# A change to a kernel

A Trainium2 kernel in raw Bass. Each change is traced through the code before it is run; then its result is given, and at the end why.

## The inputs

From the reference program:

~~~python
D_MODEL = 1024
BATCH = 1
SEQ = 256
DEPTH = 1
D_FF = 2816
F_GROUPS = 4
F_GROUP_CH = 128
F_WIDTH = F_GROUPS * F_GROUP_CH
DA_HEADS = 4
DA_HEAD_DIM = 64
DA_V_DIM = 2 * DA_HEAD_DIM
QK_WIDTH = DA_HEADS * 2 * DA_HEAD_DIM
V_WIDTH = DA_HEADS * DA_V_DIM
GATE_WIDTH = 2 * D_MODEL
IN_WIDTH = F_WIDTH + 2 * QK_WIDTH + V_WIDTH + GATE_WIDTH
REL_BUCKETS = 32
REL_MAX_DIST = 128
Q_BLOCK = 128
NORM_EPS = 1e-6
SUBLN_EPS = 1e-5
DEPTH_2 = 2
CHUNK = 64
N_A_LAYERS = DEPTH_2 // 2
N_B_LAYERS = DEPTH_2 - N_A_LAYERS
A_WIDTH = 2 * D_MODEL
A_GROUP_LEN = 128
A_HEAD_CH = 128
A_HEADS = A_WIDTH // A_HEAD_CH
B_HEAD_DIM = 64
B_HEADS = D_MODEL // B_HEAD_DIM
B_WIDTH = B_HEADS * B_HEAD_DIM
B_PREV_CHUNKS = 8
B_BAND = (B_PREV_CHUNKS + 1) * CHUNK
B_LEFT_PAD = B_PREV_CHUNKS * CHUNK
REL_CLIP = 256
N_REL = 2 * REL_CLIP + 1
EPS = 1e-6
NEG_INF = -1e30
_drawn_inputs = setup_inputs
def setup_inputs(seed=0):
    out = dict(first_inputs(seed))
    for name, value in second_inputs(seed + 1).items():
        if name != "x":
            out[name + "_2"] = value
    return out
def setup_inputs(seed=0):
    import zlib
    import numpy as np
    out = dict(_drawn_inputs(seed))
    spreads = {}
    factors = {'ffn1_norm': 4.879,
     'mix_norm': 2.947,
     'lambda_k1': 8.0,
     'lambda_q2': 8.0,
     'subln_g': 7.006,
     'ffn2_norm': 6.946,
     'a_norm_g_2': 3.753,
     'a_ln_g_2': 8.0,
     'a_ln_b_2': 8.0,
     'kv_norm_g_2': 8.0,
     'b_norm_g_2': 8.0,
     'final_norm_g_2': 2.843}
    for name, (base, spread) in spreads.items():
        noise = np.random.default_rng([zlib.crc32(name.encode()), seed]).standard_normal(out[name].shape)
        drawn = base * np.exp(spread * noise) if base else spread * noise
        out[name] = __import__('jax').numpy.asarray(drawn.astype(out[name].dtype))
    for name, factor in factors.items():
        out[name] = (out[name] * factor).astype(out[name].dtype)
    return out
~~~

## The kernel

This version passes the check below. Parts that the changes do not touch are left out, as marked.

~~~python
from contextlib import ExitStack
import numpy as np
import concourse.bass as bass
from concourse import mybir
from concourse.alu_op_type import AluOpType as ALU
P = 128
TOK = 256
NT = TOK // P
D = 1024
KD = D // P
BC = 256
FF = 2816
NF = FF // BC
# ... lines 14 to 43 left out
NTH = {b: n for n, b in enumerate(BLOCKS)}
NB = len(BLOCKS)
NRAW, NHL = 4, 4
# ... lines 47 to 55 left out
RS_COL = {("norm", g, t): (32 + 2 * g + t, 1) for g in (0, 1) for t in range(NT)}
RS_COL |= {("head", 0): (74, 4), ("head", 1): (74, 4)}
RS_COL |= {("norm", 2, t): (36 + t, 1) for t in range(NT)} | {("pair", t): (38 + 2 * t, 2) for t in range(NT)}
RS_COL |= {("ln",): (72, 2)}
RS_COL |= {("norm", g, t): (32 + 2 * g + t, 1) for g in (5, 7) for t in range(NT)}
RS_ORDER = list(RS_COL)
GAINS = ["ffn1_norm", "mix_norm", "ffn2_norm", "final_norm", "a_norm_g_2", "kv_norm_g_2", "b_norm_g_2",
         "final_norm_g_2"]
def rows_done(g, t, half=1):
    return 2 * UNITS.index((g, t)) + half + 1
def squares_done(g, t):
    return 2 * [u for u in UNITS if u[0] != 6].index((g, t)) + 2
SEMS = {
    "hi": "hi parts of weight blocks", "lo": "lo parts of weight blocks", "used": "weight blocks multiplied",
    "x_in0": "x of token tile 0 loaded", "x_in1": "x of token tile 1 loaded",
# ... lines 71 to 77 stand in the diff
    "silu": "first gate (bank G) -> SA", "act_b": "second gate (bank U) -> SB", "h": "h in SBUF",
    "warm": "tables loaded ahead", "hh": "hi part of h", "hl": "lo part of h", "hT": "h of token-major blocks transposed",
    "yab_f": "Fourier half of a yab block multiplied", "gated_f": "Fourier branch gated", "gated_o": "attention branch gated",
    "bias_pos": "positions, bucket table and steps loaded", "bias_rel": "steps of bias_prepare",
    "bias_sign": "ScalarE's signs of key - query - step", "bias_prod": "its products of them with head 3's rises",
    "bias_dve": "VectorE's sums (3 heads a step)", "bias_acc": "GpSimd's additions for head 3",
    "bias_out": "heads 0 and 1 -> SBUF",
    "lam": "VectorE's steps of lambda", "lam_act": "exponentials of lambda",
    "m_q": "Q -> SBUF", "m_k": "K -> SBUF", "m_v": "V -> SBUF", "m_uf": "Fourier input -> SBUF",
    "m_s": "score banks", "m_add": "bias added", "m_max": "row maxima", "m_neg": "negated maxima",
    "m_exp": "exponentials", "m_rcp": "1 / row sums", "m_c2": "lambda / row sum", "m_t2": "second softmax scaled",
    "m_attn": "attention rows", "m_pT_ps": "attention transposed", "m_pT": "and in SBUF", "m_pv": "attention * V",
    "m_on": "o -> SBUF", "m_sq": "o squared", "m_ssq": "sums of o squared", "m_onn": "o normalised (4 a step)",
    "m_oT": "o transposed", "m_oT_hi": "its hi part", "m_oT_lo": "its lo part",
    "m_t1_ps": "channel DFT", "m_t1a": "token tile 0 of it in SBUF", "m_t1b": "token tile 1",
    "m_ft_ps": "token DFT", "m_ft_hi": "its hi part", "m_ft_lo": "its lo part",
    "a_xg": "half rows of X times the final norm's gain", "a_pair": "steps of the two norms' variances",
    "a_v": "v after gelu", "a_bn": "its statistics by 256", "a_mv": "its mean and variance (a token tile each)",
    "a_mu": "its negated mean", "a_zero": "W_s^T masked part",
    "a_par0": "LayerNorm parameters loaded, even blocks", "a_par1": "odd blocks", "a_ws": "W_s loaded", "a_wt_ps": "W_s transposed",
    "a_wt": "and in SBUF (2 parts)", "a_vg": "(v - mean) * gain (2 tiles)", "a_vs": "v after LayerNorm (2 tiles)",
# ... lines 99 to 105 left out
def build(nc, T, out):
# ... lines 107 to 109 left out
    with ctx:
        KB = 1024
        cursor = [-(-nc.sbuf_base // 64) * 64]
        def at(name, cols, dt, offset):
# ... lines 114 to 118 left out
        def sb(name, cols, dt=f32):
            return at(name, cols, dt, region(4 * cols))
        RAW = [sb(f"raw{s}", KD * BC) for s in range(NRAW)]
        HI = [sb(f"hi{s}", KD * BC, f32r) for s in range(NHL)]
        LO = [sb(f"lo{s}", KD * BC, f32r) for s in range(NHL)]
        X = sb("residual", NT * D)
        XN = sb("xn", NT * D)
# ... lines 126 to 128 left out
        GAIN = [sb("gain0", D), sb("gain1", D)]
# ... lines 130 to 132 left out
        IDENT = sb("ident", P)
        ST = sb("stats", 112)
# ... lines 135 to 144 left out
        UF = at("ufT", 512, f32, a0 + 16 * KB)
# ... lines 146 to 159 left out
        WS = at("ws", 2 * P, f32, a0 + 6 * KB)
# ... lines 161 to 165 left out
        PTB = at("probsT", 4 * 3 * P, f32, a0 + 16 * KB)
# ... lines 167 to 170 left out
        G, U, M, R = [ctx.enter_context(nc.psum_tensor(n, [P, 512], f32)) for n in ("pG", "pU", "pM", "pR")]
        ACC = [ctx.enter_context(nc.psum_tensor(f"pAcc{i}", [P, 512], f32)) for i in range(4)]
        XBANK, XBANK_M, XBANK_B = (G, U, M, R), (G, U, R, ACC[0]), (ACC[2], ACC[3], R, ACC[0])
        S = {n: ctx.enter_context(nc.semaphore("s_" + n)) for n in SEMS}
# ... lines 175 to 193 left out
        def load_block(sp, n):
            ph, kind, i = BLOCKS[n]
            s = n % NRAW
            if n >= NRAW:
                sp.wait_ge(S["lo"], n - NRAW + 1)
            if kind == "yab":
                dst = v3(RAW[s][:, :], KD)
                sp.dma_start(dst[:, 0:4, :], cols_of(T["w_fourier_out"][0], i)).then_inc(full[s], 16)
                sp.dma_start(dst[:, 4:8, :], cols_of(T["w_attn_out"][0], i)).then_inc(full[s], 16)
            elif (ph, kind) in ROWS:
                dst = RAW[s][:, :].rearrange("p (r c) -> p r c", r=2)
                sp.dma_start(dst, rows_of(ROWS[ph, kind], i)).then_inc(full[s], 16)
            else:
                w, j = COLS[ph, kind]
                sp.dma_start(v3(RAW[s][:, :], KD), cols_of(w, j + i)).then_inc(full[s], 16)
        def hi(act, n):
            if n < NB:
                act.wait_ge(full[n % NRAW], LANDED[n])
                if n >= NHL:
                    act.wait_ge(S["used"], n - NHL + 1)
                act.activation(HI[n % NHL][:, :], RAW[n % NRAW][:, :], ACT.Copy).then_inc(S["hi"], 1)
# ... lines 215 to 226 left out
        def load_gain(sp, n):
            w = T[GAINS[n]]
            w = w if len(w.shape) == 1 else w[0]
            if n > 1:
                sp.wait_ge(S["xn"], rows_done(n - 2, 1))
            sp.dma_start(GAIN[n % 2][:, :], w.partition_broadcast(P)).then_inc(S[f"gain{n % 2}"], 16)
        def to_features(pe, n, bank, x, k0=0, nk=KD, half_way=0):
            wh, wl = v3(HI[n % NHL][:, :], KD), v3(LO[n % NHL][:, :], KD)
            for f in range(2):
                o = bank[:, f * TOK:(f + 1) * TOK]
                for k in range(nk):
                    if half_way and f == 0 and k == nk // 2:
                        pe.wait_ge(S["xt_lo"], half_way)
                    xh, xl = (v3(x[c][:, :], nk)[:, k, :] for c in range(2))
# ... lines 241 to 243 left out
                    end = pe.matmul(o, wl[:, k0 + k, f * P:(f + 1) * P], xh, start=False, stop=(k == nk - 1))
            return end
        def to_tokens(pe, n, bank, x, tiles=range(NT), half_way=0, ks=range(KD)):
            wh, wl = v3(HI[n % NHL][:, :], KD), v3(LO[n % NHL][:, :], KD)
            for t in tiles:
                o = bank[:, t * BC:(t + 1) * BC]
                for k in ks:
                    if half_way and k == KD // 2:
                        pe.wait_ge(S["xt_lo"], half_way)
                    xh, xl = (v3(x[c][:, :], KD)[:, k, t * P:(t + 1) * P] for c in range(2))
                    pe.matmul(o, xh, wh[:, k, :], start=(k == 0), stop=False)
                    pe.matmul(o, xh, wl[:, k, :], start=False, stop=False)
                    end = pe.matmul(o, xl, wh[:, k, :], start=False, stop=(k == KD - 1))
            return end
        CONTRACT = {"ffn1": "down", "gates": "wout", "ffn2": "down", "gmlp": "aout", "chunk": "bout"}
        COUNT = {"ffn1": NF, "gates": 4, "ffn2": NF, "gmlp": 8, "chunk": 4}
        def h_parts(ph, i):
            if ph == "chunk":
                return HH2[i % 2], HL2[i % 2]
            return (HH_LAST, HL_LAST) if i == COUNT[ph] - 1 else (HH, HL)
        def contract_part(pe, ph, i, t, halves=(0, 1)):
            n = NTH[ph, CONTRACT[ph], i]
            wh, wl = (w[n % NHL][:, :].rearrange("p (r c) -> p r c", r=2) for w in (HI, LO))
            xh, xl = h_parts(ph, i)
            for r in range(2):
                hh, hl = (h[:, r * TOK + t * P:r * TOK + (t + 1) * P] for h in (xh, xl))
                for m, (a, w) in enumerate(((hh, wh), (hh, wl), (hl, wh))):
# ... lines 271 to 276 stand in the diff
            pe.wait_ge(S["hl"], H0[ph] + i + 1)
        def contract(pe, ph, i):
            contract_ready(pe, ph, i)
            contract_part(pe, ph, i, 0)
            contract_part(pe, ph, i, 1).then_inc(S["used"], 1)
        def contract_last(pe, ph, q=None):
            a, b = COUNT[ph] - 2, COUNT[ph] - 1
            contract_ready(pe, ph, a)
            contract_part(pe, ph, a, 0)
            contract_ready(pe, ph, b)
            contract_part(pe, ph, b, 0, (0,)).then_inc(S["acc_end"], 1)
            contract_part(pe, ph, b, 0, (1,)).then_inc(S["acc_end"], 1)
            contract_part(pe, ph, a, 1).then_inc(S["used"], 1)
            contract_part(pe, ph, b, 1, (0,)).then_inc(S["acc_end"], 1)
            if q is not None:
                transposes(pe, q, 0)
            contract_part(pe, ph, b, 1, (1,)).then_inc(S["used"], 1)
        def xt_bank(q, b):
            return (XBANK_B if q == 5 else XBANK_M if q in (1, 4) else XBANK)[b]
        def transposes(pe, q, t):
            g = q if q < 3 else q + 1
            for half in range(2):
                b = 2 * t + half
                pe.wait_ge(S["xn"], rows_done(g, t, half))
                for k in range(4):
                    c = t * D + (4 * half + k) * P
                    end = pe.transpose(xt_bank(q, b)[:, k * P:(k + 1) * P], XN[:, c:c + P], IDENT[:, :])
                end.then_inc(S["xt_ps"], 1)
        def pe_ffn(pe, ph, q, after=None):
            for i in range(NF):
# ... lines 307 to 311 left out
                if i == 0 and ph == "ffn1":
                    pe.wait_ge(S["xt_lo"], 4 * q + 3)
                    to_features(pe, n, G, XT, half_way=4 * q + 4).then_inc(S["used"], 1)
                    pe.wait_ge(S["lo"], n + 2)
                    to_features(pe, n + 1, U, XT).then_inc(S["used"], 1)
                elif i == 0:
                    pe.wait_ge(S["silu"], H0[ph])
                    pe.wait_ge(S["xt_lo"], 4 * q + 1)
# ... lines 320 to 324 left out
                    pe.wait_ge(S["xt_lo"], 4 * q + 3)
                    to_tokens(pe, n, G, XT, (1,), half_way=4 * q + 4).then_inc(S["used"], 1)
                    to_tokens(pe, n + 1, U, XT, (1,)).then_inc(S["used"], 1)
                else:
                    pe.wait_ge(S["silu"], H0[ph] + i)
                    to_features(pe, n, G, XT).then_inc(S["used"], 1)
                    pe.wait_ge(S["lo"], n + 2)
                    pe.wait_ge(S["h"], H0[ph] + i)
                    if i == 1 and ph != "ffn1":
                        for r in range(2):
                            for t in range(NT):
                                end = pe.transpose(M[:, r * TOK + t * P:r * TOK + (t + 1) * P],
                                                   H[:, t * BC + r * P:t * BC + (r + 1) * P], IDENT[:, :])
                        end.then_inc(S["hT"], 1)
                    to_features(pe, n + 1, U, XT).then_inc(S["used"], 1)
# ... lines 340 to 342 left out
        def m_scores(pe, j):
# ... lines 344 to 349 left out
            for h in range(2):
                for s in range(2):
                    r = slice(s * DH, (s + 1) * DH)
                    for qt in range(NT):
                        end = pe.matmul(ACC[2 * h + s][:, qt * TOK:(qt + 1) * TOK],
                                        QT1[r, h * TOK + qt * P:h * TOK + (qt + 1) * P],
                                        KT1[r, h * TOK:(h + 1) * TOK], start=True, stop=True)
                    end.then_inc(S["m_s"], 1)
        def m_dft1(pe, j):
# ... lines 359 to 361 left out
            for t, bank in enumerate((M, R)):
                for g in range(2):
                    end = pe.matmul(bank[:, g * 256:(g + 1) * 256], UF[:, g * TOK + t * P:g * TOK + (t + 1) * P],
                                    CC[:, :], start=True, stop=True)
            end.then_inc(S["m_t1_ps"], 1)
        def m_dft2(pe, j):
            pe.wait_ge(S["m_t1a"], j + 1)
            pe.wait_ge(S["m_t1b"], j + 1)
            for g in range(2):
                for n in range(4):
                    t, c = n // 2, n % 2
                    end = pe.matmul(R[:, g * TOK:(g + 1) * TOK],
                                    (SA, SB)[t][:, g * 256 + c * P:g * 256 + (c + 1) * P],
                                    CS[:, (2 * t + c) * TOK:(2 * t + c + 1) * TOK], start=(n == 0), stop=(n == 3))
            end.then_inc(S["m_ft_ps"], 1)
        def m_pT(pe, j):
            for h in range(2):
                pe.wait_ge(S["m_attn"], 4 * j + 2 * h + 2)
                for qt in range(NT):
                    for kt in range(2):
                        end = pe.transpose(ACC[h][:, kt * TOK + qt * P:kt * TOK + (qt + 1) * P],
                                           XN[:, (2 * h + qt) * 512 + kt * P:(2 * h + qt) * 512 + (kt + 1) * P],
                                           IDENT[:, :])
                end.then_inc(S["m_pT_ps"], 1)
        PVB, OTB = (U, ACC[2]), (ACC[3], ACC[3])
        def m_pv(pe, j):
            pe.wait_ge(S["m_pT"], 2 * j + 2)
            pe.wait_ge(S["m_k"], 2)
            for qt in range(NT):
                for h in range(2):
                    for kt in range(2):
                        end = pe.matmul(PVB[j][:, (2 * qt + h) * P:(2 * qt + h + 1) * P],
# ... lines 394 to 396 left out
        def m_oT(pe, j):
# ... lines 398 to 400 left out
            for qt in range(NT):
                for h in range(2):
                    end = pe.transpose(OTB[j][:, h * TOK + qt * P:h * TOK + (qt + 1) * P],
# ... lines 404 to 482 left out
        def pe_gmlp(pe):
# ... lines 484 to 504 left out
            def w_s_transposed(i):
# ... lines 506 to 508 left out
                for h in range(2):
                    end = pe.transpose(R[:, h * P:(h + 1) * P], WS[:, h * P:(h + 1) * P], IDENT[:, :])
                end.then_inc(S["a_wt_ps"], 1)
            def mix(i):
# ... lines 513 to 516 left out
                for h in range(2):
                    for g in range(NT):
                        end = pe.matmul(M[:, h * TOK + g * P:h * TOK + (g + 1) * P],
# ... lines 520 to 542 left out
        def b_scores(pe, i):
# ... lines 544 to 556 left out
            tile1(G, 1, 2).then_inc(S["b_s"], 1)
# ... lines 558 to 561 left out
            tile1(U, 1, 3).then_inc(S["b_s"], 1)
            tile0(2).then_inc(S["b_s"], 1)
        def b_pT(pe, i):
            pe.wait_ge(S["b_p"], 2 * (i + 1))
            for bank in PT_ORDER[i]:
                if bank is R:
                    for h in range(4):
                        end = pe.transpose(R[:, h * P:(h + 1) * P], XN[:, D + h * P:D + (h + 1) * P], IDENT[:, :])
                else:
# ... lines 571 to 574 left out
                    for c in range(2):
                        h = c + 2 * (bank is U)
                        for kt in range(2):
                            end = pe.transpose(bank[:, (2 * c + kt) * P:(2 * c + kt + 1) * P],
                                               XN[:, h * TOK + kt * P:h * TOK + (kt + 1) * P], IDENT[:, :])
                end.then_inc(S["b_pT_ps"], 1)
        def b_pv(pe, i):
# ... lines 582 to 585 left out
            for h in range(4):
                o = PVB2[i][(h % 2) * DH:(h % 2 + 1) * DH, (h // 2) * TOK:(h // 2 + 1) * TOK]
                pe.matmul(o, v[:, h * DH:(h + 1) * DH], PTB[:, 3 * h * P:(3 * h + 2) * P], start=True, stop=False,
                          skip_group_check=True)
                end = pe.matmul(o[:, P:TOK], v[:, BC + h * DH:BC + (h + 1) * DH], PTB[:, (3 * h + 2) * P:(3 * h + 3) * P],
                                start=False, stop=True, skip_group_check=True)
            end.then_inc(S["b_pv"], 1)
        def pe_chunk(pe):
            def project(kind, i, bank, x):
                n = NTH["chunk", kind, i]
                pe.wait_ge(S["lo"], n + 1)
                (to_tokens if kind == "v" else to_features)(pe, n, bank, x).then_inc(S["used"], 1)
            n = NTH["chunk", "v", 0]
            pe.wait_ge(S["lo"], n + 1)
            pe.wait_ge(S["xt_lo"], 16 + 1)
# ... lines 601 to 605 left out
            pe.wait_ge(S["xt_lo"], 16 + 3)
            to_tokens(pe, n, M, XK, (1,), half_way=16 + 4).then_inc(S["used"], 1)
            to_tokens(pe, n + 1, ACC[1], XK, (1,)).then_inc(S["used"], 1)
# ... lines 609 to 611 left out
            pe.wait_ge(S["xt_lo"], 24)
# ... lines 613 to 640 left out
            project("k", 3, G, XK)
# ... lines 642 to 645 left out
            project("q", 3, U, XT)
# ... lines 647 to 652 left out
            b_pT(pe, 3)
            contract_ready(pe, "chunk", 2)
            contract_part(pe, "chunk", 2, 0)
            pe.wait_ge(S["b_sz"], 4)
            b_pv(pe, 3)
            contract_part(pe, "chunk", 2, 1).then_inc(S["used"], 1)
            contract_ready(pe, "chunk", 3)
# ... lines 660 to 666 stand in the diff
            act.activation(SA[:, :] if (t, c) == (1, 0) else XN[:, half_row(t, c)], X[:, half_row(t, c)], ACT.Square,
                           scale=D ** -0.5,
                           accum_out=ST[:, 4 * g + 2 * t + c:4 * g + 2 * t + c + 1]).then_inc(S["ssq"], 1)
        def variance(dve, g, t):
            dve.wait_ge(S["ssq"], squares_done(g, t))
            c = RS_COL["norm", g, t][0]
            k = 4 * g + 2 * t
            dve.tensor_scalar(ST[:, c:c + 1], ST[:, k:k + 1], ST[:, k + 1:k + 2], 1e-6, ALU.add,
                              ALU.add).then_inc(S["var"], 1)
        def power(pool, what):
            c, w = RS_COL[what]
            pool.wait_ge(S["var"], RS_ORDER.index(what) + 1)
            pool.tensor_tensor(ST[:, c:c + w], ST[:, c:c + w], HALF[:, 0:w], ALU.pow).then_inc(S["rsqrt"], 1)
        def rows(dve, g, t, dst, rstd_of=None):
            what = ("norm", g if rstd_of is None else rstd_of, t)
            c = RS_COL[what][0]
            dve.wait_ge(S["rsqrt"], RS_ORDER.index(what) + 1)
            dve.wait_ge(S[f"gain{g % 2}"], 16 * (g // 2 + 1))
            for n in range(2):
                dve.scalar_tensor_tensor(out=dst[:, half_row(t, n)], in0=X[:, half_row(t, n)], scalar=ST[:, c:c + 1],
                                         in1=GAIN[g % 2][:, n * 512:(n + 1) * 512], op0=ALU.mult,
                                         op1=ALU.mult).then_inc(S["xn"], 1)
        def add_acc(dve, t, c, scale):
            dve.scalar_tensor_tensor(out=X[:, half_row(t, c)], in0=ACC[2 * t + c][:, :], scalar=scale,
                                     in1=X[:, half_row(t, c)], op0=ALU.mult, op1=ALU.add).then_inc(S["res"], 1)
        def xt_dst(x, b):
            t, half = b // 2, b % 2
            return v3(x[:, :], KD)[:, 4 * half:4 * half + 4, t * P:(t + 1) * P]
        def xt_hi(act, q, x, b):
            act.wait_ge(S["xt_ps"], 4 * q + b + 1)
            act.activation(xt_dst(x[0], b), v3(xt_bank(q, b)[:, :], 4), ACT.Copy).then_inc(S["xt_hi"], 1)
        def xt_lo(dve, q, x, b):
            dve.wait_ge(S["xt_hi"], 4 * q + b + 1)
            dve.tensor_tensor(xt_dst(x[1], b), v3(xt_bank(q, b)[:, :], 4), xt_dst(x[0], b).bitcast(f32),
                              ALU.subtract).then_inc(S["xt_lo"], 1)
        def h_hi(act, ph, i):
            if ph == "chunk":
                if i > 1:
                    act.wait_ge(S["used"], NTH[ph, CONTRACT[ph], i - 2] + 1)
            elif 0 < i < COUNT[ph] - 1:
                act.wait_ge(S["used"], NTH[ph, CONTRACT[ph], i - 1] + 1)
            if (ph, i) == ("ffn2", 0):
                act.wait_ge(S["hT"], 1)
                act.activation(HH[:, :], M[:, :], ACT.Copy).then_inc(S["hh"], 1)
# ... lines 711 to 725 stand in the diff
                for c in range(2):
                    act.wait_ge(S["res"], 4 * r + 2 * t + c + 1)
                    square(act, g, t, c)
                hi(act, n + 2 + t)
                xt_hi(act, q, x, 2 * t)
                xt_hi(act, q, x, 2 * t + 1)
        def act_ffn(act, ph):
            for i in range(NF):
# ... lines 734 to 740 left out
                act.activation(SA[:, :], G[:, :], ACT.Silu).then_inc(S["silu"], 1)
# ... lines 742 to 761 left out
        def m_softmax_act(act, j):
            for b in range(4):
                act.wait_ge(S["m_neg"], 2 * j + b // 2 + 1)
                for s in range(2):
                    o = XN[:, b * 512 + s * TOK:b * 512 + (s + 1) * TOK]
                    act.activation(o, o, ACT.Exp, bias=ST[:, 80 + 2 * b + s:81 + 2 * b + s],
                                   accum_out=ST[:, 88 + 2 * b + s:89 + 2 * b + s]).then_inc(S["m_exp"], 1)
        def t1_act(act, n):
            act.wait_ge(S["m_t1_ps"], n)
            act.activation(SA[:, :], M[:, :], ACT.Copy).then_inc(S["m_t1a"], 1)
            act.activation(SB[:, :], R[:, :], ACT.Copy).then_inc(S["m_t1b"], 1)
        def m_pT_act(act, j):
# ... lines 774 to 776 left out
            act.activation(PT1[0][:, :], ACC[0][:, :], ACT.Copy).then_inc(S["m_pT"], 1)
            act.wait_ge(S["m_pT_ps"], 2 * j + 2)
            act.activation(PT1[1][:, :], ACC[1][:, :], ACT.Copy).then_inc(S["m_pT"], 1)
        def ft_act(act, j):
            act.wait_ge(S["m_ft_ps"], j + 1)
            act.activation(FT[0][:, 2 * j * TOK:2 * (j + 1) * TOK], R[:, :], ACT.Copy).then_inc(S["m_ft_hi"], 1)
        def oT_act(act, j):
            act.wait_ge(S["m_oT"], j + 1)
            act.activation(OT[0][:, 2 * j * TOK:2 * (j + 1) * TOK], OTB[j][:, :], ACT.Copy).then_inc(S["m_oT_hi"], 1)
        def m_q_act(act, j):
# ... lines 787 to 789 left out
            act.activation(QT1[:, :], G[:, :], ACT.Copy, scale=DH ** -0.5).then_inc(S["m_q"], 1)
        def m_k_act(act, j):
            act.wait_ge(S["used"], NTH["mixin", "k", j] + 1)
            act.activation(KT1[:, :], U[:, :], ACT.Copy).then_inc(S["m_k"], 1)
        def m_v_act(act, j):
            act.wait_ge(S["used"], NTH["mixin", "v", j] + 1)
            act.activation(V1[j][:, :], (M, ACC[1])[j][:, :], ACT.Copy).then_inc(S["m_v"], 1)
        def m_uf_act(act, j):
# ... lines 798 to 800 left out
            act.activation(UF[:, :], R[:, :], ACT.Copy).then_inc(S["m_uf"], 1)
# ... lines 802 to 827 left out
        def act_gates(act):
            n = NTH["gates", "ga", 0]
            def gate_a(i):
                act.wait_ge(S["used"], NTH["gates", "ga", i] + 1)
                act.wait_ge(S["h"], H0["gates"] + i)
                act.activation(SA[:, :], G[:, :], ACT.Sigmoid).then_inc(S["silu"], 1)
            def gate_b(i):
                act.wait_ge(S["used"], NTH["gates", "gb", i] + 1)
                act.wait_ge(S["h"], H0["gates"] + i)
                act.activation(SB[:, :], U[:, :], ACT.Sigmoid).then_inc(S["act_b"], 1)
# ... lines 838 to 871 left out
        def act_pair(act, n):
            hi(act, n + 1)
            def square_to(m, src, k):
                if m > 1:
                    act.wait_ge(S["ssq"], 12 + m - 1)
                act.activation((SA, SB)[m % 2][:, :], src, ACT.Square, scale=D ** -0.5,
                               accum_out=ST[:, k:k + 1]).then_inc(S["ssq"], 1)
# ... lines 879 to 923 left out
        def act_chunk(act):
            n = NTH["chunk", "v", 0]
            def v(i):
# ... lines 927 to 929 left out
                act.activation(V2[i % 3][:, :], (M, ACC[1], M, M)[i][:, :], ACT.Copy).then_inc(S["b_v"], 1)
            def k(i):
# ... lines 932 to 936 left out
                act.activation(KT2[:, :], G[:, :], ACT.Copy).then_inc(S["b_k"], 1)
            def q(i):
# ... lines 939 to 941 left out
                act.activation(QT2, U[:, :], ACT.Copy, scale=DH ** -0.5).then_inc(S["b_q"], 1)
# ... lines 943 to 947 left out
            def exps(i):
                for c in range(8):
# ... lines 950 to 953 left out
                    act.activation(o, o, ACT.Exp, bias=ST[:, 80 + c:81 + c],
                                   accum_out=ST[:, 88 + c:89 + c]).then_inc(S["b_exp"], 1)
            def p_t(i):
                if i:
                    act.wait_ge(S["b_pv"], i)
                for bank in PT_ORDER[i]:
                    if bank is not R:
                        two = slice(2, 4) if bank is U else slice(0, 2)
                        act.wait_ge(S["b_pT_ps"], pt_count(i, bank))
                        act.activation(v3(PTB[:, :], 4)[:, two, P:3 * P], v3(bank[:, :], 2),
                                       ACT.Copy).then_inc(S["b_pTa"], 1)
# ... lines 965 to 1017 left out
        def h_lo(dve, ph, i):
            dve.wait_ge(S["hh"], H0[ph] + i + 1)
            a, b = h_parts(ph, i)
            src = M if (ph, i) == ("ffn2", 0) else H
            dve.tensor_tensor(b[:, :], src[:, :], a[:, :].bitcast(f32), ALU.subtract).then_inc(S["hl"], 1)
        def dve_turn(dve, r, g, q, ph, scale, x, n):
            lo_half(dve, n + 1, 0)
            for c in range(2):
                dve.wait_ge(S["acc_end"], 3 * r + c + 1)
                add_acc(dve, 0, c, scale)
            lo_half(dve, n + 1, 1)
            variance(dve, g, 0)
            rows(dve, g, 0, XN)
            dve.wait_ge(S["acc_end"], 3 * r + 3)
            add_acc(dve, 1, 0, scale)
            xt_lo(dve, q, x, 0)
            xt_lo(dve, q, x, 1)
            dve.wait_ge(S["used"], NTH[ph, CONTRACT[ph], COUNT[ph] - 1] + 1)
            add_acc(dve, 1, 1, scale)
            variance(dve, g, 1)
            rows(dve, g, 1, XN)
            lo_half(dve, n + 2, 0)
            xt_lo(dve, q, x, 2)
            xt_lo(dve, q, x, 3)
# ... lines 1042 to 1066 stand in the diff
            q0 = 3 * TOK
            dve.tensor_scalar(kh, POS[:, 0:TOK], 12, None, ALU.arith_shift_right).then_inc(S["bias_rel"], 1)
            dve.tensor_scalar(kl, POS[:, 0:TOK], 4095, None, ALU.bitwise_and).then_inc(S["bias_rel"], 1)
            dve.tensor_scalar(POS[:, q0 + 2:q0 + 4], POS[:, q0:q0 + 2], 12, None,
                              ALU.arith_shift_right).then_inc(S["bias_rel"], 1)
            dve.tensor_scalar(POS[:, q0 + 4:q0 + 6], POS[:, q0:q0 + 2], 4095, None,
                              ALU.bitwise_and).then_inc(S["bias_rel"], 1)
            dve.wait_ge(S["bias_rel"], 4)
            dve.tensor_copy(ST[:, 96:100], POS[:, q0 + 2:q0 + 6]).then_inc(S["bias_rel"], 1)
            dve.wait_ge(S["bias_rel"], 5)
            for t in range(NT):
                dve.tensor_scalar(BTMP[:, t * TOK:(t + 1) * TOK], kh, ST[:, 96 + t:97 + t], 4096.0, ALU.subtract,
                                  ALU.mult).then_inc(S["bias_rel"], 1)
            dve.wait_ge(S["bias_rel"], 7)
            for t in range(NT):
                dve.scalar_tensor_tensor(out=REL[:, t * TOK:(t + 1) * TOK], in0=kl, scalar=ST[:, 98 + t:99 + t],
                                         in1=BTMP[:, t * TOK:(t + 1) * TOK], op0=ALU.subtract,
                                         op1=ALU.add).then_inc(S["bias_rel"], 1)
# ... lines 1085 to 1095 left out
            dve.tensor_tensor(BASE[:, :], RBI[:, first:first + h4], RBI[:, final:final + h4],
                              ALU.add).then_inc(S["bias_rel"], 1)
            dve.wait_ge(S["bias_rel"], 13)
            dve.tensor_scalar(rises, rises, 0.5, None, ALU.mult).then_inc(S["bias_rel"], 1)
            dve.tensor_scalar(BASE[:, :], BASE[:, :], 0.5, None, ALU.mult).then_inc(S["bias_rel"], 1)
# ... lines 1101 to 1109 left out
        def bias_sign(act, s):
# ... lines 1111 to 1119 left out
            if s == 0:
                act.activation(B1_OF[:, :, 3, :], v3(SGN[0][:, :], NT), ACT.Identity, bias=BASE[:, 3:4],
                               scale=rise).then_inc(S["bias_prod"], 1)
            else:
                if s > 2:
                    act.wait_ge(S["bias_acc"], s - 2)
                act.activation(PROD[s % 2], SGN[s % 4][:, :], ACT.Copy, scale=rise).then_inc(S["bias_prod"], 1)
        def bias_out(act):
            act.wait_ge(S["bias_dve"], 3 * NSTEP)
            for h, bank in enumerate((M, R)):
                act.activation(B1_OF[:, :, h, :], v3(bank[:, :], NT), ACT.Copy).then_inc(S["bias_out"], 1)
        def bias_sum(dve, s):
# ... lines 1132 to 1136 left out
            for h in range(3):
                rise = STAB[:, 4 * s + h:4 * s + h + 1]
                total = (v3(M[:, :], NT), v3(R[:, :], NT), B1_OF[:, :, 2, :])[h]
                if s == 0:
                    dve.tensor_scalar(total, v3(SGN[0][:, :], NT), rise, BASE[:, h:h + 1], ALU.mult,
                                      ALU.add).then_inc(S["bias_dve"], 1)
                else:
                    dve.scalar_tensor_tensor(out=total, in0=v3(SGN[s % 4][:, :], NT), scalar=rise, in1=total,
                                             op0=ALU.mult, op1=ALU.add).then_inc(S["bias_dve"], 1)
        LAM = 64
        def lambda_dve(dve):
            dve.wait_ge(S["const_in"], 16 * 7)
            for n in range(2):
                a = LQ[:, 2 * n * DH:(2 * n + 1) * DH]
                dve.tensor_tensor(a, a, LQ[:, (2 * n + 1) * DH:(2 * n + 2) * DH], ALU.mult).then_inc(S["lam"], 1)
            dve.wait_ge(S["lam"], 2)
            for n in range(2):
                dve.tensor_reduce(ST[:, LAM + n:LAM + n + 1], LQ[:, 2 * n * DH:(2 * n + 1) * DH], AX.X,
                                  ALU.add).then_inc(S["lam"], 1)
# ... lines 1156 to 1159 left out
            dve.tensor_scalar(ST[:, LAM + 5:LAM + 6], ST[:, LAM + 4:LAM + 5], -LAMBDA_INIT, None,
                              ALU.add).then_inc(S["lam"], 1)
            dve.tensor_scalar(SUBG[:, :], SUBG[:, :], 1.0 - LAMBDA_INIT, None, ALU.mult).then_inc(S["lam"], 1)
# ... lines 1163 to 1242 left out
            dve.tensor_scalar(r, r, 1.0 / VDIM1, 1e-5, ALU.mult, ALU.add).then_inc(S["var"], 1)
# ... lines 1244 to 1322 left out
                dve.tensor_scalar(v2, v2, g1, None, ALU.add).then_inc(S["var"], 1)
# ... lines 1324 to 1412 left out
            dve.tensor_scalar(ST[:, 72:74], mv[:, :, 1], 1e-6, None, ALU.add).then_inc(S["var"], 1)
# ... lines 1414 to 1439 left out
        def b_softmax(dve, i):
# ... lines 1441 to 1443 left out
            for n, bank in enumerate((G, U)):
                dve.wait_ge(S["b_s"], 4 * i + 2 * n + 1)
                dve.tensor_tensor(v3(XN[:, 0:D], 4)[:, n::2, ::-1], v3(bank[:, :], 2)[:, :, ::-1], hb[:, n::2, :],
                                  ALU.add).then_inc(S["b_add"], 1)
            dve.wait_ge(S["b_add"], 3 * i + 2)
            dve.tensor_reduce(ST[:, 80:84], v3(XN[:, 0:D], 4), AX.X, ALU.max).then_inc(S["b_max"], 1)
            dve.wait_ge(S["b_max"], 2 * i + 1)
            dve.tensor_scalar(ST[:, 80:84], ST[:, 80:84], -1.0, None, ALU.mult).then_inc(S["b_neg"], 1)
            dve.wait_ge(S["b_s"], 4 * i + 4)
            dve.tensor_tensor(v3(XN[:, D:1536], 4)[:, :, ::-1], v3(R[:, :], 4)[:, :, ::-1], hb[:, :, 0:P],
                              ALU.add).then_inc(S["b_add"], 1)
            dve.wait_ge(S["b_add"], 3 * i + 3)
            dve.tensor_reduce(ST[:, 84:88], v3(XN[:, D:1536], 4), AX.X, ALU.max).then_inc(S["b_max"], 1)
            dve.wait_ge(S["b_max"], 2 * i + 2)
            dve.tensor_scalar(ST[:, 84:88], ST[:, 84:88], -1.0, None, ALU.mult).then_inc(S["b_neg"], 1)
        def b_probs(dve, i):
# ... lines 1460 to 1462 left out
            for o, c, w in ((XN[:, 0:D], 88, TOK), (XN[:, D:1536], 92, P)):
                dve.tensor_tensor(v3(o, 4), v3(o, 4), fbc(ST[:, c:c + 4], w), ALU.mult).then_inc(S["b_p"], 1)
        def b_pT_dve(dve, i):
            if i:
                dve.wait_ge(S["b_pv"], i)
            dve.wait_ge(S["b_pT_ps"], pt_count(i, R))
            dve.tensor_copy(v3(PTB[:, :], 4)[:, :, 0:P], v3(R[:, :], 4)).then_inc(S["b_pTb"], 1)
        def b_h(dve, i):
            dve.wait_ge(S["b_pv"], i + 1)
            dve.wait_ge(S["b_sz"], i + 1)
            dve.wait_ge(S["hl"], H0["chunk"] + i)
            dve.tensor_tensor(H[:, :], PVB2[i][:, :], SA[:, :], ALU.mult).then_inc(S["h"], 1)
# ... lines 1475 to 1521 left out
        def pool_bias(pool):
            for s in range(1, NSTEP):
                pool.wait_ge(S["bias_prod"], s + 1)
                pool.wait_ge(S["lo"], AFTER_LO[s])
                if s > 1:
                    pool.wait_ge(S["bias_acc"], s - 1)
                pool.tensor_tensor(B1_OF[:, :, 3, :], B1_OF[:, :, 3, :], v3(PROD[s % 2], NT), ALU.add).then_inc(S["bias_acc"], 1)
        def load_ln_params(pool, i):
            pool.dma_start(APAR[i % 2][:, :], T["a_par"][i, :].partition_broadcast(P)).then_inc(S[f"a_par{i % 2}"], 16)
# ... lines 1531 to 1536 stand in the diff
            for t in range(NT):
                sp.dma_start(X[:, t * D:(t + 1) * D], T["x"][0, t * P:(t + 1) * P, :]).then_inc(S[f"x_in{t}"], 16)
            load_gain(sp, 0)
            for n in range(LEAD):
                load_block(sp, n)
            load_gain(sp, 1)
            for m, name in enumerate(("lambda_q1", "lambda_k1", "lambda_q2", "lambda_k2")):
                sp.dma_start(LQ[:, m * DH:(m + 1) * DH], T[name][0].partition_broadcast(P)).then_inc(S["const_in"], 16)
            sp.dma_start(SUBG[:, :], T["subln_g"][0].partition_broadcast(P)).then_inc(S["const_in"], 16)
            sp.dma_start(CC[:, :], T["dft_ch"]).then_inc(S["const_in"], 16)
            sp.dma_start(CS[:, :].rearrange("p (t c k) -> p t c k", t=NT, c=2), T["dft_tok"]).then_inc(S["const_in"], 16)
            for n in range(LEAD, NB):
                b = BLOCKS[n - LEAD]
                if b == ("gates", "ga", 0):
                    load_gain(sp, 2)
                elif b == ("ffn2", "gate", 0):
                    load_gain(sp, 3)
                elif b == ("ffn2", "gate", 1):
                    load_gain(sp, 4)
                elif b == ("gmlp", "z", 0):
                    load_gain(sp, 5)
# ... lines 1558 to 1568 stand in the diff
            pool.memset(IDENT[:, :], 0.0).then_inc(S["ident"], 1)
            pool.memset(HALF[:, :], -0.5).then_inc(S["half"], 1)
            pool.wait_ge(S["ident"], 1)
            pool.affine_select(out=IDENT[:, :], in_=IDENT[:, :], compare_op=ALU.not_equal, fill=1.0, base=0,
                               pattern=[[-1, P]], channel_multiplier=1).then_inc(S["ident"], 1)
            pool.wait_ge(S["half"], 1)
            power(pool, ("norm", 0, 0))
            power(pool, ("norm", 0, 1))
            pool_bias(pool)
            for what in RS_ORDER[2:RS_ORDER.index(("pair", 1)) + 1]:
                power(pool, what)
            pool.wait_ge(S["res"], 12)
# ... lines 1581 to 1583 left out
            power(pool, ("ln",))
            for i in range(7):
                pool.wait_ge(S["a_wt_ps"], i + 1)
                load_w_s(pool, i + 1)
                if i < 6:
                    pool.wait_ge(S["a_zu"], i + 1)
                    load_ln_params(pool, i + 2)
            power(pool, ("norm", 5, 0))
            power(pool, ("norm", 5, 1))
            pool.wait_ge(S["res"], 16)
# ... lines 1594 to 1599 stand in the diff
            act.dma_start(POS[:, 0:TOK], T["positions"][0].partition_broadcast(P),
                          allow_slow_non_contiguous=True).then_inc(S["bias_pos"], 16)
            act.dma_start(POS[:, 3 * TOK:3 * TOK + NT], T["positions"][0].rearrange("(t p) -> p t", p=P),
                          allow_slow_non_contiguous=True).then_inc(S["bias_pos"], 16)
            act.dma_start(RBI[:, :], T["rel_bias"].rearrange("b h -> (b h)").partition_broadcast(P),
                          allow_slow_non_contiguous=True).then_inc(S["bias_pos"], 16)
            act.dma_start(STAB[:, 4 * NSTEP:5 * NSTEP], T["steps"].partition_broadcast(P),
                          allow_slow_non_contiguous=True).then_inc(S["bias_pos"], 16)
            for t in range(NT):
                act.wait_ge(S[f"x_in{t}"], 16)
                square(act, 0, t, 0)
                square(act, 0, t, 1)
            xt_hi(act, 0, XT, 0)
            xt_hi(act, 0, XT, 1)
            hi(act, 0)
            xt_hi(act, 0, XT, 2)
            xt_hi(act, 0, XT, 3)
            hi(act, 1)
            hi(act, 2)
            act_ffn(act, "ffn1")
            act_turn(act, 0, 1, 1, XT, NTH["mixin", "v", 0])
            act_mixin(act)
            act_gates(act)
            act_turn(act, 1, 2, 2, XT, NTH["ffn2", "gate", 0])
            act_ffn(act, "ffn2")
            act_pair(act, NTH["vgate", "v", 0])
# ... lines 1626 to 1632 stand in the diff
            rows(dve, 0, 0, XN)
            variance(dve, 0, 1)
            rows(dve, 0, 1, XN)
            xt_lo(dve, 0, XT, 0)
            xt_lo(dve, 0, XT, 1)
            lo(dve, 0)
            xt_lo(dve, 0, XT, 2)
            xt_lo(dve, 0, XT, 3)
            lo(dve, 1)
            lo(dve, 2)
            dve_ffn(dve, "ffn1")
            dve_mixin(dve)
            dve_gates(dve)
            dve_ffn(dve, "ffn2")
# ... lines 1647 to 1655 stand in the diff
            pe_ffn(pe, "ffn1", 0, 1)
            pe_mixin(pe)
            pe_gates(pe)
            pe_ffn(pe, "ffn2", 2, 3)
            pe_gmlp(pe)
            pe_chunk(pe)
def kernel(**inputs):
# ... lines 1663 to 1672 left out
    parts = [arrays.pop(name).reshape(AW // BC, BC) for name in ("a_ln_g_2", "a_ln_b_2", "a_b_s_2")]
# ... lines 1674 to 1681 left out
~~~

## The check

Each version is built for the chip and then run in the instruction-level simulator with its race detector on. The run must end, and the outputs must be finite and agree with the reference within bounds. A version can fail by a data race, a semaphore race, a deadlock, NaN or inf, wrong values, a read of memory that it has not written, or a refusal by the build. The simulator fills memory that was never written with NaN and refuses most reads of bytes that still belong to an earlier tile.

## Change 1, to the kernel above

~~~diff
--- before.py
+++ after.py
@@ -71,7 +71,9 @@
     "const_in": "lambda vectors, subln gain and DFT matrices loaded",
     "gain0": "norm gains loaded into GAIN[0]", "gain1": "norm gains loaded into GAIN[1]",
     "ident": "identity (2 steps)", "half": "the exponent -1/2",
-    "acc_end": "banks of ACC that TensorE has ended (3 a phase; the last one counts in used)",
+    "acc_end": "banks of ACC that TensorE has ended (3 a phase; the last one, at the end its last half, counts in used)",
+    "end_gain": "halves of the last gain in banks", "end_xg": "last norm: a half row of X times the gain",
+    "end_row": "and times the power", "end_var": "all but the last quarter row in its variance",
     "res": "half rows of X that took ACC", "ssq": "half rows squared", "var": "variances for GpSimd",
     "rsqrt": "powers by GpSimd", "xn": "half rows normalised", "xt_ps": "banks of transposed rows",
     "xt_hi": "their hi parts", "xt_lo": "their lo parts", "out_done": "output stored",
@@ -271,6 +273,16 @@
                     for c in halves:
                         end = pe.matmul(ACC[2 * t + c][:, :], a, w[:, r, c * 512:(c + 1) * 512],
                                         start=(i == 0 and r == 0 and m == 0), stop=False, skip_group_check=True)
+            return end
+        def contract_end(pe, half):
+            n = NTH["chunk", "bout", 3]
+            wh, wl = (w[n % NHL][:, :].rearrange("p (r c) -> p r c", r=2) for w in (HI, LO))
+            xh, xl = h_parts("chunk", 3)
+            for r in range(2):
+                hh, hl = (h[:, r * TOK + P:(r + 1) * TOK] for h in (xh, xl))
+                for a, w in ((hh, wh), (hh, wl), (hl, wh)):
+                    end = pe.matmul(ACC[3][:, half * BC:(half + 1) * BC], a, w[:, r, 512 + half * BC:512 + (half + 1) * BC],
+                                    start=False, stop=False, skip_group_check=True)
             return end
         def contract_ready(pe, ph, i):
             pe.wait_ge(S["lo"], NTH[ph, CONTRACT[ph], i] + 1)
@@ -660,7 +672,8 @@
             contract_part(pe, "chunk", 3, 0, (0,)).then_inc(S["acc_end"], 1)
             contract_part(pe, "chunk", 3, 0, (1,)).then_inc(S["acc_end"], 1)
             contract_part(pe, "chunk", 3, 1, (0,)).then_inc(S["acc_end"], 1)
-            contract_part(pe, "chunk", 3, 1, (1,)).then_inc(S["used"], 1)
+            contract_end(pe, 0).then_inc(S["acc_end"], 1)
+            contract_end(pe, 1).then_inc(S["used"], 1)
         def half_row(t, c):
             return slice(t * D + c * 512, t * D + (c + 1) * 512)
         def square(act, g, t, c):
@@ -711,15 +724,26 @@
                 return
             act.wait_ge(S["h"], H0[ph] + i + 1)
             act.activation(h_parts(ph, i)[0][:, :], H[:, :], ACT.Copy).then_inc(S["hh"], 1)
-        def act_norm(act, r, g, q=None, x=None):
-            for t, c in ((0, 0), (0, 1), (1, 0), (1, 1)):
-                if q is not None and (t, c) == (1, 0):
-                    xt_hi(act, q, x, 0)
-                act.wait_ge(S["res"], 4 * r + 2 * t + c + 1)
-                square(act, g, t, c)
-            if q is not None:
-                for b in range(1, 4):
-                    xt_hi(act, q, x, b)
+        LAST = D + 512
+        def act_end(act):
+            act.wait_ge(S["gain1"], 16 * 4)
+            for c, bank in enumerate((G, U)):
+                act.activation(bank[:, :], GAIN[1][:, c * 512:(c + 1) * 512], ACT.Copy).then_inc(S["end_gain"], 1)
+            for t, c in ((0, 0), (0, 1), (1, 0)):
+                act.wait_ge(S["res"], 16 + 2 * t + c + 1)
+                square(act, 7, t, c)
+            for n, k in enumerate((31, 108)):
+                act.wait_ge(S["res"], 19 + n + 1)
+                cols = slice(LAST + n * BC, LAST + (n + 1) * BC)
+                act.activation(XN[:, cols], X[:, cols], ACT.Square, scale=D ** -0.5,
+                               accum_out=ST[:, k:k + 1]).then_inc(S["ssq"], 1)
+            k = RS_COL["norm", 7, 1][0]
+            act.wait_ge(S["rsqrt"], RS_ORDER.index(("norm", 7, 1)) + 1)
+            act.wait_ge(S["end_xg"], 1)
+            o = XN[:, half_row(1, 0)]
+            act.activation(o, o, ACT.Copy, scale=ST[:, k:k + 1]).then_inc(S["end_row"], 1)
+            act.wait_ge(S["end_row"], 1)
+            store(act, 1, 0)
         def act_turn(act, r, g, q, x, n):
             hi(act, n + 1)
             for t in range(NT):
@@ -1042,25 +1066,35 @@
             lo_half(dve, n + 2, 1)
             if r < 3:
                 lo(dve, n + 3)
-        def dve_residual(dve, r, g, ph, scale, dst):
+        def dve_end(dve):
+            def row(t, c):
+                k = RS_COL["norm", 7, t][0]
+                dve.wait_ge(S["rsqrt"], RS_ORDER.index(("norm", 7, t)) + 1)
+                dve.wait_ge(S["end_gain"], c + 1)
+                dve.scalar_tensor_tensor(out=XN[:, half_row(t, c)], in0=(G, U)[c][:, :], scalar=ST[:, k:k + 1],
+                                         in1=X[:, half_row(t, c)], op0=ALU.mult, op1=ALU.mult).then_inc(S["xn"], 1)
             for b in range(3):
-                dve.wait_ge(S["acc_end"], 3 * r + b + 1)
-                add_acc(dve, b // 2, b % 2, scale)
+                dve.wait_ge(S["acc_end"], 12 + b + 1)
+                add_acc(dve, b // 2, b % 2, 1.0)
                 if b == 1:
-                    variance(dve, g, 0)
-                    rows(dve, g, 0, dst)
-                    if g == 3:
-                        variance(dve, 4, 0)
-                        rows(dve, 4, 0, XN)
-            dve.wait_ge(S["used"], NTH[ph, CONTRACT[ph], COUNT[ph] - 1] + 1)
-            add_acc(dve, 1, 1, scale)
-        def dve_norm1(dve, q, g, x):
-            xt_lo(dve, q, x, 0)
-            variance(dve, g, 1)
-            xt_lo(dve, q, x, 1)
-            rows(dve, g, 1, XN)
-            xt_lo(dve, q, x, 2)
-            xt_lo(dve, q, x, 3)
+                    variance(dve, 7, 0)
+            for n in range(2):
+                if n == 0:
+                    dve.wait_ge(S["acc_end"], 12 + 4)
+                else:
+                    dve.wait_ge(S["used"], NTH["chunk", "bout", 3] + 1)
+                cols = slice(LAST + n * BC, LAST + (n + 1) * BC)
+                dve.scalar_tensor_tensor(out=X[:, cols], in0=ACC[3][:, n * BC:(n + 1) * BC], scalar=1.0, in1=X[:, cols],
+                                         op0=ALU.mult, op1=ALU.add).then_inc(S["res"], 1)
+            row(0, 0)
+            dve.wait_ge(S["ssq"], squares_done(7, 1))
+            dve.tensor_scalar(ST[:, 109:110], ST[:, 30:31], ST[:, 31:32], 1e-6, ALU.add, ALU.add).then_inc(S["end_var"], 1)
+            dve.wait_ge(S["end_var"], 1)
+            dve.wait_ge(S["ssq"], squares_done(7, 1) + 1)
+            k = RS_COL["norm", 7, 1][0]
+            dve.tensor_scalar(ST[:, k:k + 1], ST[:, 109:110], ST[:, 108:109], None, ALU.add).then_inc(S["var"], 1)
+            row(0, 1)
+            row(1, 1)
         def bias_prepare(dve):
             dve.wait_ge(S["bias_pos"], 64)
             kh, kl = POS[:, TOK:2 * TOK], POS[:, 2 * TOK:3 * TOK]
@@ -1531,6 +1565,9 @@
         def load_w_s(pool, i):
             ws = T["a_w_s_2"][0].rearrange("(n h) t s -> t n h s", h=2)
             pool.dma_start(v3(WS[:, :], 2), ws[:, i, :, :]).then_inc(S["a_ws"], 16)
+        def store(engine, t, c):
+            rows_out = out[0].rearrange("(t p) (n c) -> t n p c", p=P, n=2)
+            engine.dma_start(rows_out[t, c], XN[:, half_row(t, c)]).then_inc(S["out_done"], 16)
         block = ctx.enter_context(nc.Block())
         @block.sync
         def _(sp):
@@ -1558,11 +1595,12 @@
                     load_gain(sp, 6)
                 load_block(sp, n)
             load_gain(sp, 7)
-            rows_out = out[0].rearrange("(t p) (n c) -> t n p c", p=P, n=2)
-            for t in range(NT):
-                for n in range(2):
-                    sp.wait_ge(S["xn"], rows_done(7, t, n))
-                    sp.dma_start(rows_out[t, n], XN[:, half_row(t, n)]).then_inc(S["out_done"], 16)
+            sp.wait_ge(S["xn"], rows_done(7, 0, 0))
+            store(sp, 0, 0)
+            sp.wait_ge(S["xn"], rows_done(7, 0, 1))
+            store(sp, 0, 1)
+            sp.wait_ge(S["xn"], rows_done(7, 0, 1) + 1)
+            store(sp, 1, 1)
             sp.wait_ge(S["out_done"], 4 * 16)
         @block.gpsimd
         def _(pool):
@@ -1594,6 +1632,9 @@
             src = bass.AP(T["b_rel_bias_2"].tensor, P + 1, [[1, P], [NREL2, HEADS2], [1, TOK]])
             pool.dma_start(v3(HB[:, :], HEADS2), src).then_inc(S["b_hb"], 16)
             power(pool, ("norm", 7, 0))
+            pool.wait_ge(S["res"], 16 + 3)
+            pool.wait_ge(S["gain1"], 16 * 4)
+            pool.tensor_tensor(XN[:, half_row(1, 0)], X[:, half_row(1, 0)], GAIN[1][:, 0:512], ALU.mult).then_inc(S["end_xg"], 1)
             power(pool, ("norm", 7, 1))
         @block.scalar
         def _(act):
@@ -1626,7 +1667,7 @@
             act_gmlp(act)
             act_turn(act, 3, 5, 4, XK, NTH["chunk", "v", 0])
             act_chunk(act)
-            act_norm(act, 4, 7)
+            act_end(act)
         @block.vector
         def _(dve):
             variance(dve, 0, 0)
@@ -1647,9 +1688,7 @@
             dve_pair(dve, NTH["vgate", "v", 0])
             dve_gmlp(dve)
             dve_chunk(dve)
-            dve_residual(dve, 4, 7, "chunk", 1.0, XN)
-            variance(dve, 7, 1)
-            rows(dve, 7, 1, XN)
+            dve_end(dve)
         @block.tensor
         def _(pe):
             pe.wait_ge(S["ident"], 2)
~~~

### Trace

1. Hunks in order.
- SEMS: a new text for `acc_end`; new `end_gain`, `end_xg`, `end_row`, `end_var`.
- `contract_end`: block `("chunk","bout",3)`, token tile 1, columns 512:1024 in two halves, into `ACC[3]` columns 0:256 and then 256:512.
- `pe_chunk` tail: one part becomes `contract_end(pe, 0)` (`acc_end`) and `contract_end(pe, 1)` (`used`).
- `act_norm` becomes `act_end`: banks G and U, XN, SA, ST 31 and 108, `ssq`, `end_gain`, `end_row`, one store.
- `dve_residual` and `dve_norm1` become `dve_end`: `ACC`, X, XN, ST 109 and 47, `res`, `var`, `xn`, `end_var`.
- `store` is shared; SP stores (0,0), (0,1), (1,1).
- GpSimd: XN half row (1,0) = X * gain, `end_xg`.
- The calls on ACT and VectorE are swapped.

2. `contract_end` arithmetic. The old part multiplied `w[:, r, 512:1024]` for r = 0, 1 with (hh,wh), (hh,wl), (hl,wh), lhs columns `r*TOK+P:(r+1)*TOK`. The new one uses the same lhs columns, and weight columns 512:768 and 768:1024. Each half has 6 matmuls with `start=False`. The bank was started at i = 0, so bits are set and the sums add. Values and operands close.

3. `acc_end` counts. Phases 0 to 3 give 12. The tail gives 13, 14, 15, then 16 from half 0. VectorE waits 13, 14, 15, then `12 + 4` = 16, and `used` for the last half. No later phase counts on `acc_end`. The counts close.

4. Who may touch `ACC[3]` after `acc_end` = 16? TensorE:
`contract_end(pe, 0).then_inc(S["acc_end"], 1)`
`contract_end(pe, 1).then_inc(S["used"], 1)`
No wait stands between them, so TensorE goes straight on with six matmuls into `ACC[3][:, 256:512]`, on all 128 partitions.
VectorE, n = 0: `dve.wait_ge(S["acc_end"], 12 + 4)`, then `in0=ACC[3][:, 0:256]`.
VectorE may therefore read columns 0:256 of the bank while TensorE writes columns 256:512 of it. The bytes are disjoint, so an address overlap alone does not arise. The bank is the same: `psum_tensor([P, 512], f32)` is 2 KiB per partition, exactly one bank. The Trainium skill's PSUM page states that a TensorE write and a VectorE read in one bank and 32-partition quadrant collide even on disjoint columns, with an error and mostly wrong data read, and that guards must go by bank and quadrant.

5. Does some other wait keep VectorE back until half 1 ends? Its earlier waits are `acc_end` 15 and, at b = 1, `ssq` for (7,0). Those squares need `res` 17 and 18, `gain1` 64 and ACT's two copies into G and U. None depends on `used` of the last block. Nor does TensorE wait for VectorE after `contract_end(pe, 0)`. The pair is unordered both ways. In time, VectorE's quarter row of 256 elements takes hundreds of ns at about 1 element a cycle, and the six matmuls of 256 columns also take hundreds of ns, so an overlap is the intended effect of the split. In the old tail, each `acc_end` increment released a whole bank that TensorE did not write again: (0,0), (0,1), (1,0), then `used` for (1,1). The hazard is new and stands.

6. G and U as targets of the gain. Last readers: the chunk's softmax, the transposed probabilities, and possibly `PVB2[3]`, read by `b_h`. ACT's `h_hi` for i = 3 waits `h` ≥ H0+4, and `b_h(3)` waits `b_pv`, which follows the transposes and their copies. The h_hi call lies in left out lines, but `contract_ready` needs `hl`, hence `hh`, before the tail can run. TensorE then touches only `ACC`. VectorE reads G after `end_gain` 1 and U after 2. A VectorE read of G meets at most ACT in U, another bank. Each row takes one PSUM tensor and one SBUF tensor, which is legal.

7. `gain1` ≥ 64: loads 1, 3, 5, 7 use GAIN[1], four times 16. Load 7's own wait is only on `rows_done(5, 1)`; SP reaches it behind the block loads, which wait on `lo`. No cycle appears.

8. `res` and `ssq`. `res` begins at 16: 17, 18, 19 for half rows, 20 and 21 for quarters. ACT waits 17, 18, 19, 20, 21. `squares_done(7,1)` covers half row (1,0) and quarter 0; plus 1 covers quarter 1. ST[28:30] feeds tile 0; `ST[:,30]`, 31 and 108 feed tile 1. VectorE forms column 109 = 30 + 31 + 1e-6, waits `end_var`, and writes column 47 = 109 + 108. The same-engine read after write is guarded. Columns 108 and 109 lie in the 112; no printed line uses them otherwise.

9. `var` and `rsqrt`. (7,0) and (7,1) come last in RS_ORDER. GpSimd does the first power, then waits `res` ≥ 19 and multiplies, then takes the second. `res` 19 comes from the b = 2 addition, before VectorE waits for `rsqrt`. No deadlock.

10. XN. Squares write half rows (0,0), (0,1) and both quarters of (1,1); (1,0) goes to SA. VectorE's rows wait for `rsqrt`, which follows `var` and `ssq`, so they come after those writes. GpSimd writes (1,0) after `res` 19, later than all chunk transposes of XN. ACT scales it after `end_xg` and `rsqrt`, waits `end_row` and stores it. GpSimd touches no PSUM.

11. Stores. `xn` rises for (0,0), (0,1), (1,1), matching the three SP waits provided (7,0) precedes (7,1) in UNITS, whose definition is left out. `out_done` 64 needs all four DMAs, so which queue issued them does not matter. Closed.

12. Weighing. Numbers, coverage of columns, counts and hand-overs hold. One fault remains: VectorE's read of the first half of bank `ACC[3]` is unordered against TensorE's writes to its second half. It is present whenever VectorE reaches the quarter before TensorE ends, which the printed waits allow. The forecast is a failure reported as a PSUM bank conflict; the remaining doubt is whether the detector judges banks or only bytes.

Verdict before the run: it fails with a data race (chance of passing: 17 in 100).

### Result

The version failed with a data race.

~~~text
PsumBankConflict: PSUM bank conflict (core 0): DVE READ(pAcc3) and the earlier PE WRITE(pAcc3) both use PSUM bank 7, partitions 0-31, and nothing orders them: the earlier instruction is PE instruction #6250 and engine DVE is only synchronized with PE instructions through #6244.
Prior Instruction I-9813 :  PE Matmult out=[dt.float32@pAcc3_set+256:[[512, 128], [1, 256]]] in=[dt.float32r@hi1_54_set+1792:[[2048, 128], [1, 256]], dt.float32r@h_lo_c1_123_set+384:[[512, 128], [1, 128]]] start_tensor_calc=False stop_tensor_calc=False tile_size=(128, 128) tile_position=(0, 0)  update:S[s_used]++1
Current Instruction I-3120 : DVE TensorScalarPtr wait:S[s_acc_end]>=16 out=[dt.float32@residual_61_set+1536:[[2048, 128], [1, 256]]] in=[dt.float32@pAcc3_set:[[512, 128], [1, 256]], 1, dt.float32@residual_61_set+1536:[[2048, 128], [1, 256]]] op0=AluOpType.mult reverse0=False op1=AluOpType.add reverse1=False apply_transpose=False is_tensor_scalar_addr=False is_scalar_tensor_tensor=True is_tensor_tensor_scan=False negate_second_output=False  update:S[s_res]++1
~~~

## Trying a fix

Steps 4 and 5 found this fault: DVE I-3120, waiting `s_acc_end` >= 16, reads `pAcc3` in bank 7 beside PE I-9813, #6250, with PE ordered only through #6244. The repair keeps the overlap by putting half 1's products into `ACC[0]` after `res` 17.

~~~diff
--- before.py
+++ after.py
@@ -281,7 +281,7 @@
             for r in range(2):
                 hh, hl = (h[:, r * TOK + P:(r + 1) * TOK] for h in (xh, xl))
-                for a, w in ((hh, wh), (hh, wl), (hl, wh)):
-                    end = pe.matmul(ACC[3][:, half * BC:(half + 1) * BC], a, w[:, r, 512 + half * BC:512 + (half + 1) * BC],
-                                    start=False, stop=False, skip_group_check=True)
+                for m, (a, w) in enumerate(((hh, wh), (hh, wl), (hl, wh))):
+                    end = pe.matmul(ACC[(3, 0)[half]][:, 0:BC], a, w[:, r, 512 + half * BC:512 + (half + 1) * BC],
+                                    start=(half == 1 and r == 0 and m == 0), stop=False, skip_group_check=True)
             return end
         def contract_ready(pe, ph, i):
@@ -674,4 +674,5 @@
             contract_part(pe, "chunk", 3, 1, (0,)).then_inc(S["acc_end"], 1)
             contract_end(pe, 0).then_inc(S["acc_end"], 1)
+            pe.wait_ge(S["res"], 16 + 1)
             contract_end(pe, 1).then_inc(S["used"], 1)
         def half_row(t, c):
@@ -1079,12 +1080,11 @@
                 if b == 1:
                     variance(dve, 7, 0)
-            for n in range(2):
-                if n == 0:
-                    dve.wait_ge(S["acc_end"], 12 + 4)
-                else:
-                    dve.wait_ge(S["used"], NTH["chunk", "bout", 3] + 1)
-                cols = slice(LAST + n * BC, LAST + (n + 1) * BC)
-                dve.scalar_tensor_tensor(out=X[:, cols], in0=ACC[3][:, n * BC:(n + 1) * BC], scalar=1.0, in1=X[:, cols],
-                                         op0=ALU.mult, op1=ALU.add).then_inc(S["res"], 1)
+            dve.wait_ge(S["acc_end"], 12 + 4)
+            add_acc(dve, 1, 1, 1.0)
+            dve.wait_ge(S["res"], 16 + 4)
+            dve.wait_ge(S["used"], NTH["chunk", "bout", 3] + 1)
+            cols = slice(LAST + BC, LAST + 2 * BC)
+            dve.scalar_tensor_tensor(out=X[:, cols], in0=ACC[0][:, 0:BC], scalar=1.0, in1=X[:, cols],
+                                     op0=ALU.mult, op1=ALU.add).then_inc(S["res"], 1)
             row(0, 0)
             dve.wait_ge(S["ssq"], squares_done(7, 1))
~~~

After `acc_end` 16 TensorE writes only `ACC[0]`, whose last reader raised `res` to 17, so `ACC[3]` is free for VectorE. The first product starts `ACC[0]` afresh. VectorE adds all of `ACC[3]`, waits `res` 20 for its own write, then adds `ACC[0]`. Counts stay at 20 and 21, and `res` 17 needs only `acc_end` 13, so no cycle arises. The remaining doubt is another fault in G, U or the left-out lines. Chance of passing: 85 in 100.

The patched version passed the check.

The run passed, so the conflict is gone and no second fault showed; it ran in the simulator, not on a chip. The patch cures the fault, because the reader and the writer now use different banks. In exchange, TensorE waits for `res` 17 before half 1, and VectorE adds 512 and then 256 columns instead of 256 twice. Waiting for `used` before both quarter additions would also cure it, but would lose the overlap.

## Why change 1 failed

What decides the case is the rule of the Trainium skill's PSUM page: two engines must be kept apart by bank and 32-partition quadrant, not by columns. In the tail before the change, each `acc_end` increment, and the `used` increment of the last block, released a whole bank that TensorE did not write again. On a chip that page measures `PSUM_COLLISION` and wrong data for accesses that overlap in time, so the failing version would be harmed whenever they do.

The trace in hindsight. Step 4 decided it, with step 5 showing that no other wait orders the pair. The recount of steps 3, 8 and 11 holds: `acc_end` 13 to 16, `res` 17 to 21, `out_done` 64. The doubt in step 12, whether the detector judges "banks or only bytes", is settled: banks. Step 6 rested partly on left-out lines (the last readers of G and U, the `h_hi` call), and step 11 on the unseen order of UNITS. The patched version keeps those parts, and the check did not object to them. The overlap in time in step 5 is an estimate; the message reports missing order, not measured overlap.

To carry over. When a change signals one part of a PSUM bank as finished while TensorE goes on writing the rest, check every engine released by that signal by bank and quadrant, not by columns; an early release that keeps the overlap needs the remaining matmuls in another bank or in other quadrants.
